# A change to a kernel

A Trainium2 kernel in raw Bass. Each change is traced through the code before it is run; then its result is given, and at the end why.

## The inputs

From the reference program:

~~~python
D_MODEL = 1024
BATCH = 1
SEQ = 256
DEPTH = 2
DEC_BATCH = 1
DEC_SEQ = 256
PAST_LEN = 128
N_EVEN = (DEPTH + 1) // 2
N_ODD = DEPTH // 2
ALPHA = (2.0 * DEPTH) ** 0.25
BETA = (8.0 * DEPTH) ** -0.25
LN_EPS = 1e-5
D_FF = 2816
CONV_W = 4
CONV_PAD_LEFT = 2
ML_WIDTH = D_MODEL
ML_HEADS = 4
ML_DH = ML_WIDTH // ML_HEADS
ML_QKV_BLOCK = 4
ML_NBLK = ML_WIDTH // ML_QKV_BLOCK
ML_CHUNK = 128
LRU_WIDTH = D_MODEL
LRU_BLOCKS = 16
LRU_BDIM = LRU_WIDTH // LRU_BLOCKS
LRU_C = 8.0
HG_HEADS = 8
HG_DH = 128
HG_WIDTH = HG_HEADS * HG_DH
HG_CHUNK = 16
RET_HEADS = 4
RET_DK = 256
RET_DV = 256
RET_QK_WIDTH = RET_HEADS * RET_DK
RET_WIDTH = RET_HEADS * RET_DV
RET_CHUNK = 128
ROPE_BASE = 10000.0
EVEN_SIZES = [ML_WIDTH, ML_WIDTH, LRU_WIDTH, LRU_WIDTH]
ODD_SIZES = [HG_WIDTH] * 5 + [RET_QK_WIDTH, RET_QK_WIDTH, RET_WIDTH, RET_WIDTH]
EVEN_IN = sum(EVEN_SIZES)
ODD_IN = sum(ODD_SIZES)
kernel_name = 'hybrid_bidir_mlstm_rglru_hgrn2_retnet_encoder'
~~~

The reference program's inputs, by name, type and shape:

~~~text
x_prompt: float32 [1, 256, 1024]
x_sample: float32 [1, 256, 1024]
ffn_a_w_in: float32 [2, 1024, 5632]
ffn_a_w_out: float32 [2, 2816, 1024]
ffn_b_w_in: float32 [2, 1024, 5632]
ffn_b_w_out: float32 [2, 2816, 1024]
ln_g: float32 [2, 3, 1024]
ln_b: float32 [2, 3, 1024]
ev_w_in: float32 [1, 1024, 4096]
ev_w_out: float32 [1, 2048, 1024]
ml_conv_w: float32 [1, 4, 1024]
ml_conv_b: float32 [1, 1024]
ml_wq: float32 [1, 256, 4, 4]
ml_wk: float32 [1, 256, 4, 4]
ml_wv: float32 [1, 256, 4, 4]
ml_w_ig: float32 [1, 2, 3072, 4]
ml_b_ig: float32 [1, 2, 4]
ml_w_fg: float32 [1, 2, 3072, 4]
ml_b_fg: float32 [1, 2, 4]
ml_norm_g: float32 [1, 1024]
lru_conv_w: float32 [1, 4, 1024]
lru_conv_b: float32 [1, 1024]
lru_w_a: float32 [1, 2, 16, 64, 64]
lru_b_a: float32 [1, 2, 1024]
lru_w_x: float32 [1, 2, 16, 64, 64]
lru_b_x: float32 [1, 2, 1024]
lru_lambda: float32 [1, 2, 1024]
od_w_in: float32 [1, 1024, 9216]
od_w_out: float32 [1, 2048, 1024]
hg_lb_logits: float32 [2, 1024]
hg_norm_g: float32 [1, 1024]
ret_norm_g: float32 [1, 1024]
~~~

## The kernel

This version passes the check below. Parts that the changes do not touch are left out, as marked.

~~~python
from contextlib import ExitStack
import concourse.bass as bass
import numpy as np
from concourse import mybir
F32 = mybir.dt.float32
F32R = mybir.dt.float32r
U8 = mybir.dt.uint8
ALU = mybir.AluOpType
ACT = mybir.ActivationFunctionType
P = 128
SEQS, L = 2, 256
T = SEQS * L
SB = L // P
NB = SEQS * SB
D = 1024
KD = D // P
FF = 2816
FT = FF // P
KH = FT // 2
DEPTH = 2
# ... lines 21 to 27 stand in the diff
EV_SLOTS, OD_SLOTS = 5 * KD, 10 * KD
NH = 4
HT = 2
HG = 8
LEVELS = 7
# ... lines 33 to 53 left out
def build(nc, a):
    off = [(nc.sbuf_base + 63) // 64 * 64]
    def at(name, shape, dt, where):
        return nc.alloc_sbuf_tensor_at(name, shape, dt, offset=where)
# ... lines 58 to 62 left out
    def sb(name, shape, dt=F32, area=off):
        t = at("sb_" + name, shape, dt, area[0])
# ... lines 65 to 85 left out
    raw = sb("raw", [P, 2, D])
    wh = sb("wh", [P, 2, D], F32R)
    wl = sb("wl", [P, 2, D], F32R)
# ... lines 89 to 103 left out
    h_at = fa[0]
    h = sb("h", [P, 2, KH, T], F32R, fa)
    tsum = [at(f"sb_tsum{n}", [P, KQ4, L], F32, h_at + ((n // 2) * KH + KH - 4 + 2 * (n % 2)) * T * 4) for n in range(4)]
    lt_at = free + 2 * FT * T * 4
# ... lines 108 to 113 left out
    lt = at("sb_lt", [P, 4, T], F32, lt_at)
# ... lines 115 to 118 left out
    wgp = sb("wgp", [P, KD, 4 * NH, 4], F32, ca)
    wgr = sb("wgr", [P, 2, KD, 4 * NH], F32, ca)
    wkr = sb("wkr", [P, KD, 4, 4], F32, ca)
    assert ca[0] <= h_at
    A_AT = ((0, 1, 2, 3), (8, 9, 10, 11))
# ... lines 124 to 129 stand in the diff
    def groups(i):
        p = i % 2
        return (src[:, A_AT[p][A11]:A_AT[p][A11] + 1, :], two(S2, S3), two(A_AT[p][A12], S1), two(A_AT[p][A22], S4))
# ... lines 133 to 139 stand in the diff
    yB = ma[0]
    yhB = sb("yhB", [P, KD, T], F32R, ma)
    ylB = sb("ylB", [P, KD, T], F32R, ma)
    q_all = at("sb_q_all", [P, KD, T], F32, free)
    k_all = at("sb_k_all", [P, KD, T], F32, free + KD * T * 4)
    tmp = ma[0]
    va = [tmp]
    vT = sb("vT", [P, NB, D], F32, va)
    e0 = [ev_area[0] - 4 * T * 4]
    thT = at("sb_thT", [P, SB, ROWS], F32, e0[0] + 2048)
    den = at("sb_den", [P, SB, 4], F32, e0[0] + 3072)
    rden = at("sb_rden", [P, SB, 4], F32, e0[0] + 3072 + 64)
# ... lines 152 to 182 left out
    gst = at("sb_gst", [P, KD, T], F32, yB + KD * T * 4)
    vst = at("sb_vst", [P, KD, NB, P], F32, yB)
# ... lines 185 to 225 left out
    with ExitStack() as ctx:
# ... lines 227 to 232 left out
        hi_done, lo_done, w_used = sem("hi_done"), sem("lo_done"), sem("w_used")
# ... lines 234 to 245 left out
        silu_done, glu_done, h_done = sem("silu_done"), sem("glu_done"), sem("h_done")
        a_in, a22_in = [sem("a_in0"), sem("a_in1")], [sem("a22_in0"), sem("a22_in1")]
        s13_done, s2_done, s4_done = sem("s13_done"), sem("s2_done"), sem("s4_done")
# ... lines 249 to 252 left out
        t_sum, t_hi, t_lo = sem("t_sum"), sem("t_hi"), sem("t_lo")
# ... lines 254 to 288 left out
        stages_ffn = [n0 for kind, n0, _ in stages if kind == "ffn"]
# ... lines 290 to 320 left out
        class Slot:
            def __init__(self, n0, i, per, j, home=None):
                self.half, self.par = n0 // 2 + (per // 2) * i + j // 2, j % 2
                self.n = 2 * self.half + self.par
                self.raw, self.wh, self.wl = home[self.par] if home else (t[:, self.par, :] for t in (raw, wh, wl))
# ... lines 326 to 333 stand in the diff
        def loads(fi, i):
            return 16 * ((NS + 1 - i % 2) // 2 * fi + i // 2 + 1)
        def last_of(c, p):
            i = CHUNKS[c][1] - 1
            return i if i % 2 == p else i - 1
# ... lines 339 to 345 left out
        def _(sync):
# ... lines 347 to 349 left out
                sync.dma_start(sl.raw[:, 0:kt * P], w).then_inc(raw_in[sl.par], 16)
            def stream(w, first, n, kt, n0, begun=0):
                with sync.Fori(begun // 2, n // 2) as i:
                    for j in range(2):
                        load(slot_of(w, first + 2 * i + j), kt, Slot(n0, i, 2, j))
# ... lines 355 to 362 stand in the diff
                    after = None
                if after:
                    sync.wait_ge(hi_done, after.n + 3)
# ... lines 366 to 371 stand in the diff
                    sync.wait_ge(lo_s[3], G - 1)
                sync.dma_start(src_c[:, (at_ + 3) * T:(at_ + 4) * T], w[:, 3 * T:4 * T]).then_inc(a22_in[p], 16)
            def ffn(fi, n0, begun):
                def fs(f):
                    return ffn_slot(n0, f)
                def plain(f):
# ... lines 378 to 387 stand in the diff
                        sync.dma_start(t[:], a[name]).then_inc(const_in, 16)
                    sync.dma_start(con[:], a["con"][:, 0:NC - P]).then_inc(const_in, 16)
                for c, (i0, i1) in enumerate(CHUNKS):
                    for i in range(i0, i1):
                        pair_in(fi, i)
                    for j in range(2):
                        sync.wait_ge(lo_s[2], NS * fi + last_of(c, j) + 1)
                        out((OUT0, OUT1)[c] + j)
                    if c == 0:
                        for f in range(OUT0 + 2, OUT1):
# ... lines 398 to 411 left out
            sync.dma_start(raw[:, 0, 0:D // 2], first[:, 0:D // 2]).then_inc(first_in, 16)
            sync.dma_start(raw[:, 0, D // 2:D], first[:, D // 2:D]).then_inc(raw_in[0], 16)
# ... lines 414 to 419 left out
            for j in range(2, 4):
                load(slot_of(a["w_in"], j), KD, ffn_slot(0, j))
            for kind, n0, fi in stages:
                if kind == "ffn":
                    ffn(fi, n0, 4 if n0 == 0 else 0)
                elif kind == "even":
                    def slot(j):
                        load(slot_of(a["w_ev"], j), KD, Slot(n0, 0, 2, j))
                    for t in range(KD):
# ... lines 429 to 435 left out
                        if t == 0:
                            sync.wait_ge(w_used, n0 + 2)
# ... lines 438 to 449 left out
                else:
                    for j in range(4):
                        load(slot_of(a["w_od"], j), KD, Slot(n0, 0, 2, j))
                    sync.wait_ge(w_used, n0 + 2)
                    sync.dma_start(odc[:], a["odc"]).then_inc(late_in, 16)
                    stream(a["w_od"], 0, OD_SLOTS, KD, n0, begun=4)
                    stream(a["w_odo"], 0, KD, KD, n0 + OD_SLOTS)
            for q in range(SEQS):
                m = SEQS * (len(stages) - 1) + q
                for k in range(KD):
                    if q == 1:
                        sync.wait_ge(x_act, len(BY_ACT) * m + k + 1)
                    elif k in BY_ACT:
# ... lines 463 to 468 left out
        def _(pool):
            pool.sem_inc(lo_done, 2)
            def lo(kt, sl):
                pool.wait_ge(hi_done, sl.n + 3)
                n = kt * P
                pool.tensor_tensor(sl.wl[:, 0:n], sl.raw[:, 0:n], sl.wh[:, 0:n].bitcast(F32),
                                   ALU.subtract).then_inc(lo_done, 1)
            def los(n, kt, n0, last, begun=False, ln=None, where=None):
                if begun:
                    lo(kt, Slot(n0, 0, 2, 2))
                with pool.Fori(int(begun), n // 2 - 1) as i:
                    for j in range(1, 3):
                        lo(kt, Slot(n0, i, 2, j, where))
                lo(kt, Slot(n0, n // 2 - 1, 2, 1, where))
                if last:
                    if ln is not None:
                        pool.wait_ge(sq_done, KD * ln + KD - 2)
                    if where:
                        pool.wait_ge(lo_done, Slot(n0, n // 2 - 1, 2, 1).n + 3)
                    lo(last, Slot(n0, n // 2 - 1, 2, 2))
            def low_of_x(n, q, tiles):
                g = SEQS * n + q
                for k in tiles:
# ... lines 492 to 494 left out
                    pool.tensor_tensor(xl[:, k, part(q)], x[:, k, part(q)], xh[:, k, part(q)].bitcast(F32),
                                       ALU.subtract).then_inc(xl_pool, 1)
            def centre(ln, q=0):
# ... lines 498 to 500 left out
                for k in SUB_POOL:
                    pool.tensor_tensor(x[:, k, part(q)], x[:, k, part(q)], mean,
                                       ALU.subtract).then_inc(sub_pool, 1)
            for q in range(SEQS):
                low_of_x(0, q, LOW_POOL)
            for st, (kind, n0, fi) in enumerate(stages):
                more = st < len(stages) - 1
                if kind == "ffn":
                    pool.wait_ge(lo_done, n0 + OUT0 + 2)
                    for f in range(OUT0, OUT1 + 1):
                        lo(KH, ffn_slot(n0, f))
                    los(KD, KH, n0 + OUT1, KD if more else 0, ln=st, where=OUT_HOME)
                elif kind == "even":
                    for j in range(2, 5):
                        lo(KD, Slot(n0, 0, 2, j))
# ... lines 516 to 526 left out
                    lo(KD, Slot(n0, 0, 2, EV_POOL))
                    with pool.Fori((EV_POOL + 1) // 2, EV_SLOTS // 2 - 1) as i:
                        for j in range(2):
                            lo(KD, Slot(n0, i, 2, j))
                    for j in range(EV_SLOTS - 2, EV_SLOTS + 1):
                        lo(KD, Slot(n0, 0, 2, j))
                    los(KD, KD, n0 + EV_SLOTS, KD if more else 0, ln=st)
                else:
                    los(OD_SLOTS, KD, n0, KD, begun=True)
# ... lines 536 to 545 left out
        def _(pe):
            pe.sem_inc(w_used, 2)
            def proj_late(bank, kt, sl, rh, rl, between=()):
# ... lines 549 to 559 left out
                mm.then_inc(w_used, 1)
            def proj(bank, kt, sl, rh, rl, start=True, stop=True, ks=None):
# ... lines 562 to 571 left out
                if end == kt:
                    mm.then_inc(w_used, 1)
# ... lines 574 to 577 left out
            def of_x(bank, sl, ks=None):
                proj(bank, KD, sl, x_h, x_l, ks=ks)
            def of_x_late(bank, sl):
                proj_late(bank, KD, sl, x_h, x_l)
            def pair(banks, sls, n, rest=None):
# ... lines 583 to 636 left out
                first_low(KD - 1).then_inc(w_used, 1)
# ... lines 638 to 641 left out
                mm.then_inc(w_used, 1)
            def first_pair():
# ... lines 644 to 701 left out
                mm.then_inc(w_used, 1)
# ... lines 703 to 706 left out
                mm.then_inc(w_used, 1)
            def product(p, i, fi, bank, start, first=False):
                G, b, t_ = NS * fi + i, BLOCK[p], {5: T1, 7: T3, 6: T2, 4: T4}.get(p)
                pe.wait_ge(hi_s[GROUP[p]], G + 1)
                pe.wait_ge(lo_s[GROUP[p]], G + 1)
                if first and t_ is not None:
                    pe.wait_ge(t_lo, 4 * fi + t_ + 1)
                out = ps[:, bank, 0:L]
# ... lines 715 to 722 left out
                    pe.matmul(out, w_l, x_h_, start=False, stop=False, skip_group_check=True)
                    mm = pe.matmul(out, w_h, x_l_, start=False, stop=k == KQ4 - 1,
                                   skip_group_check=True)
                if p in p_mm:
                    mm.then_inc(p_mm[p], 1)
# ... lines 728 to 736 stand in the diff
                    product(1, i, fi, 4 + 2 * (i % 2), True)
                def p4(i):
                    pe.wait_ge(seed2, NS * fi + i + 1)
                    product(4, i, fi, 4 + 2 * (i % 2), False, i == 0)
                def p3(i):
                    pe.wait_ge(c22, NS * fi + i + 1)
                    product(3, i, fi, 2 * (i % 2) + 1, False)
                def p6(i):
# ... lines 745 to 751 stand in the diff
                    product(7, i, fi, 5 + 2 * (i % 2), True, i == 0)
                def p2(i):
                    pe.wait_ge(seed1, NS * fi + i + 1)
                    product(2, i, fi, 2 * (i % 2), False)
                def p5(i):
                    pe.wait_ge(seed2, NS * fi + i + 1)
                    product(5, i, fi, 2 * (i % 2) + 1, False, i == 0)
                for i in range(i0, i1):
                    p1(i)
                    if i > i0:
                        p4(i - 1)
                        p3(i - 1)
                        p6(i)
                        p7(i)
                    else:
                        p7(i)
                        p6(i)
                    p2(i)
                    p5(i)
                p4(i1 - 1)
                p3(i1 - 1)
# ... lines 773 to 776 left out
            def ffn_in(fi, n0, st, rest):
                def fs(f):
                    return ffn_slot(n0, f)
                pe.wait_ge(glu_done, FT * fi + 2)
                if st == 0:
# ... lines 782 to 788 stand in the diff
                    if m == 0:
                        pe.wait_ge(c21, NS * fi + last_of(0, 0) + 1)
                    elif m == 1:
                        pe.wait_ge(e_out, NS * fi + last_of(0, 0) + 1)
                    else:
                        pe.wait_ge(half_out, KD * fi + m - 1)
                    if m == 0:
                        pe.wait_ge(h_done, FT * fi + KH - 1)
                        proj(4, KH, fs(OUT0), h_h, h_l, ks=(0, KH - 1))
                        pe.wait_ge(h_done, FT * fi + KH)
                        proj(4, KH, fs(OUT0), h_h, h_l, ks=(KH - 1, KH))
                    else:
                        proj(4 + m % 2, KH, fs(OUT0 + m), h_h, h_l)
                seven(fi, *CHUNKS[1])
                pe.wait_ge(c21, NS * fi + last_of(1, 0) + 1)
                pe.wait_ge(e_out, NS * fi + last_of(1, 0) + 1)
            def out_phase(ln, n0, kt, rh, rl, late, where=None):
                def tiles(i, first=False):
                    for b in range(2):
                        pe.wait_ge(y_done, YN * ln + (2 if first else 2 * i + b + 1))
                        proj(4 + b, kt, Slot(n0, i, 2, b, where), rh(first and b == 0), rl,
                             ks=(0, kt - late) if first else None)
                    if first:
                        for b in range(2):
                            proj(4 + b, kt, Slot(n0, i, 2, b, where), rh(b == 0), rl, ks=(kt - late, kt))
# ... lines 814 to 817 left out
                for b in range(2):
                    pe.wait_ge(y_done, YN * ln + b + 3)
                    proj_late(4 + b, kt, Slot(n0, 1, 2, b, where), rh(False), rl, {2: centre} if b == 0 else {})
# ... lines 821 to 824 left out
                proj(4, kt, Slot(n0, last, 2, 0, where), rh(False), rl)
                def half(q, first, end):
                    sl = Slot(n0, last, 2, 1, where)
# ... lines 828 to 835 left out
                def sums(q, bank, src, start):
                    return pe.matmul(ps[:, bank[q], part(q)], cn("mean_d"), src[:, part(q)], start=start, stop=not start)
# ... lines 838 to 845 left out
                sl = Slot(n0, last, 2, 1, where)
# ... lines 847 to 858 left out
                half(1, 4, kt).then_inc(w_used, 1)
# ... lines 860 to 862 left out
            def head_var(c, bank, src):
                pe.wait_ge(rsq_done, c + 1)
                pe.wait_ge(hv_done, c + 1)
                pe.matmul(ps[:, bank, :], cn("mean_256"), src, start=True, stop=True).then_inc(hvar_mm, 1)
# ... lines 867 to 1029 left out
            def odd(n0, st, rest):
# ... lines 1031 to 1144 left out
                def scores(r, bank):
                    for q in range(SEQS):
                        for sb_ in range(SB):
                            for z in range(HT):
                                o = q * L + sb_ * P
                                mm = pe.matmul(ps[:, bank + q, sb_ * L:(sb_ + 1) * L], rk[:, r % 2, z, o:o + P],
                                               rq[:, r % 2, z, q * L:(q + 1) * L], start=z == 0, stop=z == HT - 1)
                    mm.then_inc(rqk_mm, 1)
                def values(r, bank):
                    pe.wait_ge(ratt_done, r + 1)
                    for z in range(HT):
                        for q in range(SEQS):
                            for sb_ in range(SB):
                                mm = pe.matmul(ps[:, bank + z, q * L:(q + 1) * L], vst[:, HT * r + z, q * SB + sb_, :],
# ... lines 1159 to 1205 left out
            for st, (kind, n0, fi) in enumerate(stages):
                if kind == "ffn":
# ... lines 1208 to 1211 left out
                    def ffn_y(fresh):
                        def tile(k):
                            if fresh and k in (0, KH - 1):
                                pe.wait_ge(h_done, FT * (fi + 1) - (k == 0))
                            return h_h(k)
                        return tile
                    rest = out_phase(st, n0 + OUT1, KH, ffn_y, h_l, 1, OUT_HOME)
# ... lines 1219 to 1236 left out
        def _(act):
            def split(kt, sl, free_at=None):
                act.wait_ge(raw_in[sl.par], 16 * (sl.half + 1))
                act.wait_ge(w_used, sl.n + 1 if free_at is None else free_at)
                act.activation(sl.wh[:, 0:kt * P], sl.raw[:, 0:kt * P], ACT.Copy).then_inc(hi_done, 1)
            def ln_and_exp():
                act.preload_act_table_set("natural_log_exp_and_others")
            def used(sl):
                act.wait_ge(w_used, sl.n + 3)
# ... lines 1246 to 1257 left out
            def ffn(fi, n0, nxt, ln):
                def fs(f):
                    return ffn_slot(n0, f)
                def silu_plain(j, bank):
                    used(fs(2 * j))
                    act.wait_ge(glu_done, FT * fi + j + 1)
                    act.activation(sg[:, j % 2, :], ps[:, bank, :], ACT.Silu).then_inc(silu_done, 1)
# ... lines 1265 to 1271 stand in the diff
                        if g in (0, 2):
                            act.wait_ge(a_in[p], count)
                        if g == 1:
                            act.wait_ge(s2_done, G + 1)
                        elif g == 2:
                            act.wait_ge(s13_done, G + 1)
                        elif g == 3:
                            act.wait_ge(a22_in[p], count)
                            act.wait_ge(s4_done, G + 1)
                        if i == i0:
                            used(fs(last_slot - 1 + g // 2))
                        elif g == 0:
                            act.wait_ge(p_mm[1], G)
                        elif g == 1:
                            act.wait_ge(p_mm[6], G)
                            act.wait_ge(p_mm[7], G)
                        elif g == 2:
                            act.wait_ge(p_mm[5], G)
                        else:
                            act.wait_ge(p_mm[3], G)
                        lo_, hi_at = GROUP_AT[g]
                        act.activation(hi[:, lo_:hi_at, :], groups(i)[g], ACT.Copy).then_inc(hi_s[g], 1)
                    def copy1(i):
                        act.wait_ge(p_mm[1], NS * fi + i + 1)
                        if i in (0, 1):
                            act.wait_ge(glu_done, FT * fi + i + 3)
# ... lines 1298 to 1303 left out
                    def copy_e(i):
                        G, p = NS * fi + i, i % 2
                        act.wait_ge(p_mm[7], G + 1)
                        if G >= 2:
                            act.wait_ge(c21, G - 1)
                            act.wait_ge(c22, G - 1)
                        act.activation(e_s[:, p, :], ps[:, 5 + 2 * p, 0:L], ACT.Copy).then_inc(e_out, 1)
                    def silu(i):
                        j, p = tile_of(i), i % 2
                        act.wait_ge(p_mm[3], NS * fi + i + 1)
                        act.wait_ge(glu_done, FT * fi + j + 1)
                        act.activation(sg[:, j % 2, :].rearrange("p (s t) -> p s t", s=SEQS),
                                       ps[:, 2 * p:2 * p + 2, 0:L], ACT.Silu).then_inc(silu_done, 1)
                    def high(i):
                        j = tile_of(i)
                        act.wait_ge(glu_done, FT * fi + j + 3)
                        act.activation(h[:, 0, j % KH, :], hf[:, j % 2, :], ACT.Copy).then_inc(hh_done, 1)
                    split_hi(0, i0)
                    split_hi(1, i0)
                    if plain:
# ... lines 1324 to 1330 stand in the diff
                            silu(i - 1)
                        split_hi(3, i)
                        copy2(i)
                        if i > i0:
                            high(i - 1)
                        copy_e(i)
                        if i < i1 - 1:
                            split_hi(1, i + 1)
                    act.wait_ge(p_mm[7], NS * fi + i1)
                    split(KH, fs(outs_))
                    silu(i1 - 1)
                    high(i1 - 1)
                    act.wait_ge(p_mm[3], NS * fi + i1)
# ... lines 1344 to 1358 stand in the diff
                if ln == 0:
                    constants()
                out_splits(n0 + OUT1, KH, nxt, ln, 2, OUT_HOME)
            def out_splits(n0, kt, nxt, ln, begun=1, where=None):
                def squares(k):
# ... lines 1364 to 1367 left out
                for j in range(begun, 5):
                    split(kt, Slot(n0, 0, 2, j, where))
# ... lines 1370 to 1373 left out
                with act.Fori(2, KD // 2 - 1) as i:
                    for j in range(1, 3):
                        split(kt, Slot(n0, i, 2, j, where))
                        squares(2 * i + j - 2)
                split(kt, Slot(n0, KD // 2 - 1, 2, 1, where))
                squares(KD - 3)
                if nxt:
                    split(KD, Slot(n0, KD // 2 - 1, 2, 2))
                squares(KD - 2)
            def layer_norm(ln):
# ... lines 1384 to 1402 left out
                def tile(q, k):
# ... lines 1404 to 1411 left out
                    elif more:
# ... lines 1413 to 1426 left out
                if more:
                    split(KD, Slot(stages[ln + 1][1], 0, 2, 1))
# ... lines 1429 to 1448 left out
            def even(n0):
# ... lines 1450 to 1491 left out
                def gates(t, which=(0, 1)):
                    for g in which:
# ... lines 1494 to 1523 left out
                early = (1, 2)
# ... lines 1525 to 1714 left out
            act.activation(wh[:, 0, 0:D // 2], raw[:, 0, 0:D // 2], ACT.Copy).then_inc(first_hi, 1)
            act.wait_ge(raw_in[0], 16)
            act.activation(wh[:, 0, D // 2:D], raw[:, 0, D // 2:D], ACT.Copy).then_inc(hi_done, 1)
            for q in range(SEQS):
                for k in range(KD):
                    act.wait_ge(x_in[q][k // 2], 16)
                    act.activation(xh[:, k, part(q)], x[:, k, part(q)], ACT.Copy).then_inc(xh_done, 1)
                    if q == 1 and k == 1:
                        split(KD, Slot(0, 0, 2, 1))
            for st, (kind, n0, fi) in enumerate(stages):
# ... lines 1725 to 1727 left out
                elif kind == "even":
# ... lines 1729 to 1735 left out
        def _(dve):
            steps = [0]
            def step(ins, n=None):
                steps[0] += 1
                ins.then_inc(step_done, 1)
                dve.wait_ge(step_done, steps[0] + loop[0])
            loop = [0]
            class passes:
                def __init__(self, var, n, per):
                    self.var, self.n, self.per = var, n, per
                def __enter__(self):
                    loop[0], self.at = self.per * self.var, steps[0]
                def __exit__(self, *_):
                    assert steps[0] - self.at == self.per, (steps[0] - self.at, self.per)
                    steps[0] += self.per * (self.n - 1)
                    loop[0] = 0
            def constants():
# ... lines 1753 to 1756 left out
                dve.tensor_tensor(lb[:, 0, :], l0, lb[:, 2, :], ALU.subtract)
                dve.tensor_tensor(lb[:, 1, :], l1, lb[:, 2, :], ALU.subtract).then_inc(prep_d, 1)
# ... lines 1759 to 1778 left out
            def ffn(fi, n0, st):
                def fs(f):
                    return ffn_slot(n0, f)
                def lo(f):
                    sl = fs(f)
                    dve.wait_ge(lo_done, sl.n + 2)
                    dve.wait_ge(hi_done, sl.n + 3)
                    dve.tensor_tensor(sl.wl[:, 0:D], sl.raw[:, 0:D], sl.wh[:, 0:D].bitcast(F32),
                                      ALU.subtract).then_inc(lo_done, 1)
                def t_low(n):
                    dve.wait_ge(t_hi, 4 * fi + n + 1)
                    dve.tensor_tensor(tt[:, 1, n, :, :], tsum[n][:], tt[:, 0, n, :, :].bitcast(F32),
                                      ALU.subtract).then_inc(t_lo, 1)
                def plain(j, bank):
                    dve.wait_ge(silu_done, FT * fi + j + 1)
                    dve.wait_ge(w_used, fs(2 * j + 1).n + 3)
                    if j >= 2:
                        dve.wait_ge(h_done, FT * fi + j - 1)
                    dve.scalar_tensor_tensor(hf[:, j % 2, :], sg[:, j % 2, :], 0.5, ps[:, bank, :], ALU.mult,
                                             ALU.mult).then_inc(glu_done, 1)
                    dve.wait_ge(glu_done, FT * fi + j + 3)
                    h_j = h[:, 0, j % KH, :]
                    step(dve.tensor_copy(h_j, hf[:, j % 2, :]))
                    dve.tensor_tensor(h[:, 1, j % KH, :], hf[:, j % 2, :], h_j.bitcast(F32),
                                      ALU.subtract).then_inc(h_done, 1)
                def s13(i):
                    p, G = i % 2, NS * fi + i
                    if G:
                        dve.wait_ge(lo_s[2], G)
                        dve.wait_ge(lo_s[1], G)
                    count = loads(fi, i)
                    dve.wait_ge(a_in[p], count)
                    dve.wait_ge(a22_in[p], count)
                    A = A_AT[p][0]
                    dve.tensor_tensor(src[:, S3:S1 + 1, :], src[:, A + A21:A + A21 + 1, :].to_broadcast([P, 2, T]),
                                      src[:, A + A11:A + A22 + 1:A22 - A11, :], ALU.add).then_inc(s13_done, 1)
                def s2(i):
                    dve.wait_ge(s13_done, NS * fi + i + 1)
                    if NS * fi + i:
                        dve.wait_ge(s4_done, NS * fi + i)
                    dve.tensor_tensor(src[:, S2, :], src[:, S1, :], src[:, A_AT[i % 2][A11], :],
                                      ALU.add).then_inc(s2_done, 1)
                def s4(i):
                    dve.wait_ge(s2_done, NS * fi + i + 1)
                    if NS * fi + i:
                        dve.wait_ge(lo_s[3], NS * fi + i)
                    dve.tensor_tensor(src[:, S4, :], src[:, S2, :], src[:, A_AT[i % 2][A12], :],
                                      ALU.add).then_inc(s4_done, 1)
                def split_low(g, i):
                    dve.wait_ge(hi_s[g], NS * fi + i + 1)
                    a_, b_ = GROUP_AT[g]
                    dve.tensor_tensor(low[:, a_:b_, :], groups(i)[g], hi[:, a_:b_, :].bitcast(F32),
                                      ALU.subtract).then_inc(lo_s[g], 1)
                def up_second(i):
                    G, p = NS * fi + i, i % 2
                    dve.wait_ge(p_mm[5], G + 1)
                    dve.wait_ge(e_out, G + 1)
                    dve.wait_ge(glu_done, FT * fi + tile_of(i) + 1)
                    dve.tensor_tensor(up[:, p, L:T], ps[:, 2 * p + 1, 0:L], e_s[:, p, :], ALU.add).then_inc(c22, 1)
                def up_first(i):
                    G, p = NS * fi + i, i % 2
                    dve.wait_ge(p_mm[4], G + 1)
                    dve.tensor_tensor(up[:, p, 0:L], ps[:, 4 + 2 * p, 0:L], e_s[:, p, :], ALU.add).then_inc(c21, 1)
                def glu(i):
                    G, p, j = NS * fi + i, i % 2, tile_of(i)
                    dve.wait_ge(silu_done, FT * fi + j + 1)
                    dve.wait_ge(c21, G + 1)
                    dve.wait_ge(c22, G + 1)
                    dve.wait_ge(h_done, FT * fi + j - 1)
                    dve.scalar_tensor_tensor(hf[:, j % 2, :], sg[:, j % 2, :], -0.5, up[:, p, :], ALU.mult,
                                             ALU.mult).then_inc(glu_done, 1)
                def h_low(i):
                    j = tile_of(i)
                    dve.wait_ge(hh_done, NS * fi + i + 1)
                    dve.tensor_tensor(h[:, 1, j % KH, :], hf[:, j % 2, :], h[:, 0, j % KH, :].bitcast(F32),
                                      ALU.subtract).then_inc(h_done, 1)
                def half_add(m):
# ... lines 1856 to 1873 stand in the diff
                            up_first(i - 1)
                        if i < i1 - 1:
                            s13(i + 1)
                            s2(i + 1)
                        if i > i0:
                            glu(i - 1)
                        split_low(3, i)
                        if i > i0:
                            h_low(i - 1)
                        if i < i1 - 1:
                            split_low(1, i + 1)
                    up_second(i1 - 1)
                    up_first(i1 - 1)
                    glu(i1 - 1)
                    h_low(i1 - 1)
                if st == 0:
                    dve.wait_ge(xh_done, SEQS * KD)
                else:
                    dve.wait_ge(x_act, len(BY_ACT) * SEQS * st)
# ... lines 1893 to 1917 stand in the diff
                s2(CHUNKS[1][0])
                half_add(KD - 2)
                seven(*CHUNKS[1])
            def residual(ln, n0):
# ... lines 1922 to 1925 left out
                for k in range(2):
                    dve.wait_ge(w_used, done(0, k))
# ... lines 1928 to 1930 left out
                dve.tensor_tensor(x[:, 0, :], x[:, 0, :], c, ALU.subtract)
                step(dve.tensor_tensor(x[:, 1, :], x[:, 1, :], c, ALU.subtract))
# ... lines 1933 to 1936 left out
                def from_c(x_k):
                    return dve.tensor_tensor(x_k, x_k, c, ALU.subtract)
                def add(x_k, b, used):
                    dve.wait_ge(w_used, used)
# ... lines 1941 to 1962 left out
            def layer_norm(ln, slots):
                more = ln < len(stages) - 1
                own_, zero = KD - len(SUB_POOL), ps[:, VAR_BANK[0], part(1)]
                def last(q):
# ... lines 1967 to 1969 left out
                    else:
                        dve.wait_ge(w_used, slots + 2)
                    dve.tensor_tensor(x7, x7, ps[:, 5 - q, part(q)], ALU.add).then_inc(y_done, 1)
                def variance(q):
# ... lines 1974 to 1978 left out
                    dve.scalar_tensor_tensor(lt[:, 3, part(q)], ps[:, VAR_BANK[q], part(q)], EPS, lt[:, 0, part(q)],
                                             ALU.add, ALU.subtract).then_inc(var_in, 1)
                def sub(q, k):
# ... lines 1982 to 1984 left out
                    elif k == 0 and more:
                        dve.wait_ge(msq_done, SEQS * ln + 2)
                    elif k == 0:
                        dve.wait_ge(mean_ev, ln + 2)
                    dve.tensor_tensor(x_k, x_k, ps[:, MEAN_BANK[q], part(q)], ALU.subtract).then_inc(sub_done, 1)
# ... lines 1990 to 2029 left out
            def low_of_x(n, q, k):
# ... lines 2031 to 2034 left out
                dve.tensor_tensor(xl[:, k, part(q)], x[:, k, part(q)], xh[:, k, part(q)].bitcast(F32),
                                  ALU.subtract).then_inc(xl_dve, 1)
            def head_eps(c, bank, r):
                dve.wait_ge(hvar_mm, c + 1)
                dve.tensor_scalar(r, ps[:, bank, :], EPS, None, ALU.add).then_inc(hvar_in, 1)
            def head_norm(c, v, r, g, tile, z_, yh, yl):
                dve.wait_ge(hrstd_done, 2 * c + 2)
                step(dve.tensor_tensor(v, v, r[:, None, :].to_broadcast([P, HT, T]), ALU.mult))
                for z in range(HT):
                    ins = dve.scalar_tensor_tensor(v[:, z, :], v[:, z, :], vc(g, tile + z), z_[:, z, :], ALU.mult,
                                                   ALU.mult)
                step(ins)
                y_h = yh[:, bass.ds(tile, HT), :]
                step(dve.tensor_copy(y_h, v))
                dve.tensor_tensor(yl[:, bass.ds(tile, HT), :], v, y_h.bitcast(F32),
                                  ALU.subtract).then_inc(mix_done, 1)
# ... lines 2051 to 2053 left out
            def conv(src, dst, w, b, t):
                for j in range(4):
                    wj = vc(w, KD * j + t)
                    if j:
                        ins = dve.scalar_tensor_tensor(dst[:], src[:, :, j:j + L], wj, dst[:], ALU.mult, ALU.add)
                    elif b:
                        ins = dve.tensor_scalar(dst[:], src[:, :, 0:L], wj, vc(b, t), ALU.mult, ALU.add)
                    else:
                        ins = dve.tensor_scalar(dst[:], src[:, :, 0:L], wj, None, ALU.mult)
                    if j < 3:
                        step(ins)
                return ins
            def even(n0):
# ... lines 2067 to 2075 left out
                def scans(t):
                    for q in range(SEQS):
                        c = slice(q * L, (q + 1) * L)
                        dve.tensor_tensor_scan(ix[:, 0, c], la[:, 0, c], root[:, 0, c], 0.0, ALU.mult, ALU.add)
                        ins = dve.tensor_tensor_scan(ix[:, 1, c][:, ::-1], la[:, 1, c][:, ::-1],
                                                     root[:, 1, c][:, ::-1], 0.0, ALU.mult, ALU.add)
                    ins.then_inc(scan_done, 1)
                    dve.wait_ge(scan_done, t + 1)
                def recurrent_out(t):
# ... lines 2085 to 2091 left out
                    dve.tensor_tensor(ylB[:, t, :], out[:], yhB[:, t, :].bitcast(F32),
                                      ALU.subtract).then_inc(mix_done, 1)
# ... lines 2094 to 2104 left out
                def lo(j):
                    sl = Slot(n0, 0, 2, j)
                    if j == 5:
                        dve.wait_ge(lo_done, sl.n + 2)
                    dve.wait_ge(hi_done, sl.n + 3)
                    dve.tensor_tensor(sl.wl[:, 0:D], sl.raw[:, 0:D], sl.wh[:, 0:D].bitcast(F32), ALU.subtract).then_inc(lo_done, 1)
# ... lines 2111 to 2148 left out
                def scan(dst, d0, d1, op0, op1):
                    for d in range(2):
# ... lines 2151 to 2153 left out
                        ins = dve.tensor_tensor_scan(way(dst[r, :]), d0(r, way), way(d1[r, :]), 0.0, op0, op1)
# ... lines 2155 to 2157 left out
                dve.scalar_tensor_tensor(gi[:], ps[0:ROWS, 4, 0:L], gb[0:ROWS, 0:1], g2[:], ALU.add,
                                         ALU.subtract).then_inc(g_done, 1)
# ... lines 2160 to 2172 left out
                def early_out(f):
                    n = ev_at(f"f{f}")
                    dve.wait_ge(w_used, Slot(n0, 0, 2, n).n + 3)
# ... lines 2176 to 2184 left out
                for h in range(NH):
                    for d, E in enumerate((Ef, Eb)):
                        dve.wait_ge(mb_mm, 4 * h + 3 + d)
                        for q in range(SEQS):
# ... lines 2189 to 2195 left out
                            ins = dve.scalar_tensor_tensor(E[:, q, L:L + P], ps[:, 2 + d, o:o + P], part,
                                                           tri[:, m:m + P], ALU.add, ALU.min)
                        ins.then_inc(t_done, 1)
# ... lines 2199 to 2201 left out
                    for d, E in enumerate((Ef, Eb)):
# ... lines 2203 to 2207 left out
                        ins = dve.tensor_reduce(den[:, d, 2 * d:2 * d + 2], E[:, :, L:L + P], mybir.AxisListType.X,
# ... lines 2209 to 2215 left out
                    for q in range(SEQS):
                        dve.tensor_scalar(att[:, q, 0, :], Eb[:, q, 0:L], r(1, 0, q), None, ALU.mult)
                        ins = dve.tensor_scalar(att[:, q, 1, :], Ef[:, q, 0:L], r(0, 1, q), None, ALU.mult)
                    step(ins)
                    for q in range(SEQS):
                        dve.scalar_tensor_tensor(att[:, q, 0, 0:P], Ef[:, q, L:L + P], r(0, 0, q), att[:, q, 0, 0:P],
                                                 ALU.mult, ALU.add)
                        ins = dve.scalar_tensor_tensor(att[:, q, 1, P:L], Eb[:, q, L:L + P], r(1, 1, q),
                                                       att[:, q, 1, P:L], ALU.mult, ALU.add)
                    ins.then_inc(att_done, 1)
# ... lines 2226 to 2239 left out
            def odd(n0):
# ... lines 2241 to 2260 left out
                def out_of(h):
# ... lines 2262 to 2265 left out
                    dve.tensor_tensor(ylA[:, h, :], ho[:], yhA[:, h, :].bitcast(F32),
                                      ALU.subtract).then_inc(mix_done, 1)
# ... lines 2268 to 2272 left out
                def value_centre(r):
                    for z in range(HT):
                        v = vst[:, HT * r + z, :, :]
                        ins = dve.tensor_tensor(v, v, vmean[:, :, None].to_broadcast([P, NB, P]), ALU.subtract)
# ... lines 2277 to 2317 left out
                def rope(r, bank, dst, done, j):
                    dve.wait_ge(w_used, Slot(n0, 0, 2, j).n + 3)
                    t1, t2 = seqs(ps[:, bank, :]), seqs(ps[:, bank + 1, :])
                    co, si = (v[:, None, :].to_broadcast([P, SEQS, L]) for v in (cos, sin))
                    for k, (t_, v) in enumerate(((t1, co), (t2, si), (t1, si), (t2, co))):
                        ins = dve.tensor_tensor(seqs(rt[:, k, :]), t_, v, ALU.mult)
# ... lines 2324 to 2327 left out
                def early_out(r, z):
                    dve.wait_ge(w_used, Slot(n0, 0, 2, od_ret(r, 4 + z) if r < NH - 1 else od_ret(r, z)).n + 3)
# ... lines 2330 to 2338 left out
                def ret(r):
                    c, more = NH + r, r < NH - 1
                    dve.wait_ge(rqk_mm, r + 1)
                    for st in range(SB):
                        o = 2 * L + 3 * P * r + P * (1 - st)
                        at = 4 if r == 0 else 6
                        ins = dve.tensor_tensor(ratt[:, :, st, :], ps[:, at:at + 2, st * L:(st + 1) * L],
                                                odc[:, None, o:o + L].to_broadcast([P, SEQS, L]), ALU.mult)
                    ins.then_inc(ratt_done, 1)
# ... lines 2348 to 2367 left out
            def first_lows():
                def lo(par, c0, c1, done):
                    c = slice(c0, c1)
                    dve.tensor_tensor(wl[:, par, c], raw[:, par, c], wh[:, par, c].bitcast(F32),
                                      ALU.subtract).then_inc(done, 1)
# ... lines 2373 to 2383 left out
            dve.sem_inc(glu_done, 2)
# ... lines 2385 to 2437 left out
def _layout(v):
# ... lines 2439 to 2472 left out
    f, at = odo[0::2], 5 + 7 * HG - 1
# ... lines 2474 to 2515 left out
~~~

## The check

Each version is built for the chip and then run in the instruction-level simulator with its race detector on. The run must end, and the outputs must be finite and agree with the reference within bounds. A version can fail by a data race, a semaphore race, a deadlock, NaN or inf, wrong values, a read of memory that it has not written, or a refusal by the build. The simulator fills memory that was never written with NaN and refuses most reads of bytes that still belong to an earlier tile. The race detector takes semaphore waits and drains, with what follows from them, as order. Queue order serves between TensorE's matmuls and transposes, except in the row-tile case below; on another engine it does not order a compute instruction's write after an earlier compute instruction's read, whatever the distance. It also counts as data races, when nothing orders them, two engines on one PSUM bank and 32-partition quadrant, reads included; two matmuls from different row tiles of one tiling mode into one bank and quadrant; and two Pool instructions in which different Q7 cores both read or both write the same 16 partitions, the cores being counted from each operand's start partition. A wait on an engine's compute instruction covers its earlier compute instructions. Most reads of SBUF or PSUM bytes last written under another tensor's name are refused, padding included.

## Change 1, to the kernel above

~~~diff
--- before.py
+++ after.py
@@ -21,7 +21,7 @@
 ALPHA = (2.0 * DEPTH) ** 0.25
 EPS = 1e-5
 KQ4 = KD // 2
-PLAIN = 3
+PLAIN = 2
 CHUNKS = ((0, KH - PLAIN), (KH - PLAIN, FT - PLAIN))
 NS = FT - PLAIN
 OUT0, OUT1 = 2 * PLAIN, 2 * PLAIN + KD
@@ -124,6 +124,7 @@
     A11, A21, A12, A22 = range(4)
     S2, S3, S1, S4 = range(4, 8)
     src_c, hi_c, low_c = (t[:].rearrange("p b c -> p (b c)") for t in (src, hi, low))
+    raw_h = at("sb_raw_h", [P, 2, D], F32, h_at + 3 * T * 4)
     def two(a, b):
         v = src[:, a:b + 1:b - a, :] if b > a else src[:, a:b - 1:b - a, :]
         return v
@@ -133,7 +134,7 @@
     GROUP_AT = ((0, 1), (1, 3), (3, 5), (5, 7))
     BLOCK = {1: 0, 6: 1, 7: 2, 2: 3, 5: 4, 4: 5, 3: 6}
     GROUP = {1: 0, 6: 1, 7: 1, 2: 2, 5: 2, 4: 3, 3: 3}
-    T1, T3, T2, T4 = range(4)
+    T3, T2, T1, T4 = range(4)
     ma = [free]
     yhA = sb("yhA", [P, KD, T], F32R, ma)
     ylA = sb("ylA", [P, KD, T], F32R, ma)
@@ -326,8 +327,9 @@
         def home(raw0, raw1):
             return ((src_c[:, raw0 * T:], hi_c, low_c), (src_c[:, raw1 * T:], hi_c[:, 4 * T:], low_c[:, 4 * T:]))
         OUT_HOME = home(0, 8)
+        IN_HOME = ((raw_h[:, 0, :], hi_c, low_c), (raw_h[:, 1, :], hi_c[:, 4 * T:], low_c[:, 4 * T:]))
         def ffn_slot(n0, f):
-            where = None if f < 2 else home(0, 2) if f < 4 else home(8, 10) if f < OUT0 else OUT_HOME
+            where = None if f < 2 else IN_HOME if f < OUT0 else OUT_HOME
             return Slot(n0, f // 2, 2, f % 2, where)
         def tile_of(i):
             return i + PLAIN
@@ -355,8 +357,10 @@
             def pair_in(fi, i):
                 G, p = NS * fi + i, i % 2
                 w = slot_of(a["w_s"], G)
+                if i == 1:
+                    sync.wait_ge(w_used, ffn_slot(stages_ffn[fi], 1).n + 3)
                 if i in (0, 1):
-                    after = ffn_slot(stages_ffn[fi], 3 + 2 * i)
+                    after = ffn_slot(stages_ffn[fi], 1)
                 elif i in (CHUNKS[1][0], CHUNKS[1][0] + 1):
                     after = ffn_slot(stages_ffn[fi], OUT1 - 2 + i % 2)
                 else:
@@ -366,6 +370,7 @@
                     sync.wait_ge(lo_done, after.n + 3)
                 else:
                     sync.wait_ge(lo_s[2], G - 1)
+                    sync.wait_ge(s4_done, G - 1)
                 at_ = A_AT[p][0]
                 sync.dma_start(src_c[:, at_ * T:(at_ + 3) * T], w[:, 0:3 * T]).then_inc(a_in[p], 16)
                 if not after:
@@ -378,10 +383,9 @@
                     load(slot_of(a["w_in"], OUT0 * fi + f), KD, fs(f))
                 def out(f):
                     load(slot_of(a["w_out"], 2 * KD * fi + f - OUT0), KH, fs(f))
-                for f in range(begun, 4):
-                    plain(f)
-                for f in (4, 5):
-                    sync.wait_ge(w_used, fs(f - 4).n + 3)
+                for f in range(begun, OUT0):
+                    if f == 2:
+                        sync.wait_ge(w_used, n0 + 2)
                     plain(f)
                 if fi == 0:
                     for t, name in ((vec, "vec"), (w4, "w4"), (gb, "gb"), (sel, "sel")):
@@ -728,9 +732,7 @@
             def seven(fi, i0, i1):
                 def p1(i):
                     G = NS * fi + i
-                    if i == 1:
-                        pe.wait_ge(glu_done, FT * fi + 2 + 3)
-                    elif i == CHUNKS[1][0]:
+                    if i == CHUNKS[1][0] + 1:
                         pe.wait_ge(half_out, KD * fi + KD - 1)
                     if i > 1:
                         pe.wait_ge(c21, G - 1)
@@ -745,7 +747,7 @@
                     pe.wait_ge(seed1, NS * fi + i + 1)
                     product(6, i, fi, 4 + 2 * (i % 2), False, i == 0)
                 def p7(i):
-                    if i == CHUNKS[1][0]:
+                    if i == CHUNKS[1][0] + 1:
                         pe.wait_ge(half_out, KD * (fi + 1))
                     if i > 1:
                         pe.wait_ge(e_out, NS * fi + i - 1)
@@ -782,7 +784,7 @@
                     first_pair()
                 else:
                     pair((0, 1), (fs(0), fs(1)), st, rest)
-                for f, bank in ((2, 2), (3, 3), (4, 6), (5, 7)):
+                for f, bank in ((2, 2), (3, 3)):
                     of_x_late(bank, fs(f))
                 seven(fi, *CHUNKS[0])
                 for m in range(KD):
@@ -1265,7 +1267,7 @@
                 def hi_t(n):
                     act.wait_ge(t_sum, 4 * fi + n + 1)
                     act.activation(tt[:, 0, n, :, :], tsum[n][:], ACT.Copy).then_inc(t_hi, 1)
-                def seven(i0, i1, last_slot, outs_, plain=None):
+                def seven(i0, i1, last_slot, outs_, plain=None, early=None, later=None):
                     def split_hi(g, i):
                         G, p = NS * fi + i, i % 2
                         count = loads(fi, i)
@@ -1324,7 +1326,11 @@
                         silu_plain(*plain)
                     for i in range(i0, i1):
                         split_hi(2, i)
+                        if i == i0 and early:
+                            early()
                         copy1(i)
+                        if i == i0 and later:
+                            later()
                         if i < i1 - 1:
                             split_hi(0, i + 1)
                         if i > i0:
@@ -1344,15 +1350,10 @@
                     split(KH, fs(outs_ + 1))
                 for f in (2, 3):
                     split(KD, fs(f), n0 + 2)
-                hi_t(T1)
                 hi_t(T3)
                 silu_plain(0, 0)
                 hi_t(T2)
-                hi_t(T4)
-                split(KD, fs(4))
-                silu_plain(1, 2)
-                split(KD, fs(5))
-                seven(*CHUNKS[0], OUT0 - 1, OUT0, (2, 6))
+                seven(*CHUNKS[0], OUT0 - 1, OUT0, (1, 2), lambda: hi_t(T1), lambda: hi_t(T4))
                 for f in range(OUT0 + 2, OUT1):
                     split(KH, fs(f))
                 seven(*CHUNKS[1], OUT1 - 1, OUT1)
@@ -1856,18 +1857,28 @@
                     dve.wait_ge(w_used, fs(OUT0 + m).n + 3)
                     dve.scalar_tensor_tensor(x[:, m, :], x[:, m, :], ALPHA, ps[:, 4 + m % 2, :], ALU.mult,
                                              ALU.add).then_inc(half_out, 1)
-                def seven(i0, i1, plain_=None):
+                def seven(i0, i1):
                     split_low(0, i0)
                     split_low(1, i0)
-                    if i0:
+                    if i0 == 0:
+                        split_low(2, 0)
+                        t_sums(T1, T4)
+                        t_low(T1)
+                        s4(0)
+                        t_low(T4)
+                        split_low(0, 1)
+                        split_low(3, 0)
+                        plain(1, 3)
+                        s13(1)
+                        s2(1)
+                        split_low(1, 1)
+                    else:
                         half_add(KD - 1)
-                    for i in range(i0, i1):
+                    for i in range(max(i0, 1), i1):
                         if i > i0:
                             up_second(i - 1)
                         s4(i)
                         split_low(2, i)
-                        if i == i0 and plain_:
-                            plain(*plain_)
                         if i < i1 - 1:
                             split_low(0, i + 1)
                         if i > i0:
@@ -1893,25 +1904,28 @@
                     dve.wait_ge(x_dve, len(BY_DVE) * SEQS * st)
                 b11, b12 = x[:, 0:KQ4, part(0)], x[:, 0:KQ4, part(1)]
                 b21, b22 = x[:, KQ4:KD, part(0)], x[:, KQ4:KD, part(1)]
+                def t_sums(*which):
+                    for n in which:
+                        if n == T1:
+                            ins = dve.tensor_tensor(tsum[T1][:], b11, b12, ALU.subtract)
+                        elif n == T3:
+                            ins = dve.tensor_tensor(tsum[T3][:], b22, b12, ALU.subtract)
+                        elif n == T2:
+                            dve.wait_ge(t_sum, 4 * fi + T3 + 1)
+                            ins = dve.scalar_tensor_tensor(tsum[T2][:], tsum[T3][:], -1.0, b11, ALU.mult, ALU.subtract)
+                        else:
+                            dve.wait_ge(t_sum, 4 * fi + T2 + 1)
+                            ins = dve.scalar_tensor_tensor(tsum[T4][:], tsum[T2][:], -1.0, b21, ALU.mult, ALU.subtract)
+                        ins.then_inc(t_sum, 1)
                 lo(2)
-                dve.tensor_tensor(tsum[T1][:], b11, b12, ALU.subtract).then_inc(t_sum, 1)
-                dve.tensor_tensor(tsum[T3][:], b22, b12, ALU.subtract).then_inc(t_sum, 1)
+                t_sums(T3, T2)
                 lo(3)
-                dve.wait_ge(t_sum, 4 * fi + 2)
-                dve.scalar_tensor_tensor(tsum[T2][:], tsum[T3][:], -1.0, b11, ALU.mult, ALU.subtract).then_inc(t_sum, 1)
-                dve.wait_ge(t_sum, 4 * fi + 3)
-                dve.scalar_tensor_tensor(tsum[T4][:], tsum[T2][:], -1.0, b21, ALU.mult, ALU.subtract).then_inc(t_sum, 1)
-                t_low(T1)
                 t_low(T3)
                 plain(0, 1)
                 t_low(T2)
-                t_low(T4)
-                lo(4)
-                plain(1, 3)
                 s13(0)
                 s2(0)
-                lo(5)
-                seven(*CHUNKS[0], (2, 7))
+                seven(*CHUNKS[0])
                 for m in range(KD - 2):
                     half_add(m)
                 s13(CHUNKS[1][0])
~~~

### Trace

1. Hunks in order.
- `PLAIN = 2`: CHUNKS ((0,9),(9,20)), NS 20, OUT0 4, OUT1 12.
- `raw_h`: 8192 bytes at `h_at + 3*T*4`, F32.
- T order becomes T3, T2, T1, T4, touching `tsum`, `tt`, `t_sum`, `t_hi`, `t_lo`.
- `IN_HOME`: slots 2 and 3 take raw from `raw_h`.
- `pair_in`: `after` is slot 1; pair 1 waits on `w_used`; later pairs without `after` also wait on `s4_done`.
- Plain loads: slots 4 and 5 go; a `w_used` wait precedes slot 2.
- PE: the `glu_done` wait of p1(1) goes; the `half_out` waits move to i = 10; banks 6 and 7 leave the plain products.
- ACT: `early` and `later` hooks; the last plain silu is (1, 2).
- DVE: i = 0 unrolled, `t_sums` in two halves, `plain(1, 3)` moved.

2. Parity. NS is even, so G and i have the same parity. `loads(1,0)` = 16*(10+0+1) = 176, ten even pairs in the first ffn plus one. `loads(0,9)` = 16*5 = 80, for pairs 1,3,5,7,9. `last_of(0,0)` = 8, `last_of(0,1)` = 7, `last_of(1,0)` = 18, `last_of(1,1)` = 19. `tile_of(8)` = 10 = KH-1, so chunk 0 fills exactly eleven h tiles.

3. Does `raw_h` overlap live data? T*4 = 2048, so it covers h tiles 3 to 6 of plane 0. `tsum` n = 0..3 starts at flat tiles 7, 9, 18, 20, two tiles each. Plain tiles write tiles 0 and 1 of each plane. The first overwrite is high(1), tile 3. It waits for `glu_done` of tile 3, and DVE issued that glu after `lo(2)` and `lo(3)`, which waited on the ACT reads through `hi_done`. The overwrite is ordered after both readers.

4. Who fills `raw_h`, and over what? The DMA writes it under that name, and split and lo read the same name through `sl.raw`. For fi = 0, slots 2 and 3 are loaded at the start, and no printed line writes these bytes earlier. For later ffns, `sync.wait_ge(w_used, n0 + 2)` means slot n0-1 was consumed, since slot n gives n+3 from the initial 2. All PE reads of the old h or mixer outputs for that stage are then complete. Layer-norm scratch is written while h is still being read in an ffn output phase, which keeps it off h; its exact addresses are in omitted lines.

5. src reuse. Pair 0 writes tiles 0-3 after slot 1 is split; in later ffns the sync queue has also passed the n0+2 wait. Pair 1 writes tiles 8-11 after slot 1 is consumed. At i = 2 the wait is `lo_s[2] >= 1`. Now split_low(2,0) stands before s4(0), which still reads A12, tile 2. Does the DMA run over it? The new `sync.wait_ge(s4_done, G - 1)` asks for 1, which is s4(0). At i = 11 the same form asks for s4(9). Tile 3 waits on `lo_s[3]`.

6. Chunk border. Pair 9 has p = 1 and `after` = slot 11, whose raw is at tile 8; pair 10 has slot 10 at tile 0. Both homes match. A22 tiles 11 and 3 were last read at i = 7 and 8, and slot 11's split comes after PE consumed h tile 10, so after all of DVE's chunk 0. `out(4)` waits lo_s[2] >= 9 for tiles 0-2 and `out(5)` waits 8 for tiles 8-10. In these trips s4 stands before split_low(2), so that wait covers it.

7. PSUM at the border. Chunk 0 ends on i = 8, banks 4 and 5. m = 0 waits c21 >= 9 and m = 1 waits e_out >= 9, both for i = 8. i = 9 uses banks 6, 7, 2, 3, untouched by the half outputs. p1(10) writes bank 4 after half_out 7 (m = 6), and p7(10) writes bank 5 after half_out 8. The final waits ask for 19, i = 18, the last user of banks 4 and 5. Banks 6 and 7 of i = 19 are read before h_done reaches FT*(fi+1), for which the first output pair waits before any later bank is used.

8. Removed p1(1) wait. It protected banks 6 and 7 from plain tile 2, which no longer exists. Banks 0,1 and 2,3 hold tiles 0 and 1. copy1(0) waits glu_done 3 and copy1(1) waits 4 (base 2), so bank 3 has been read by plain(1) before reseeding.

9. T values. DVE increments t_sum for T3, T2, T1, T4, giving 1 to 4. T2 waits 1 and T4 waits 2. ACT converts in that order, and t_low follows it. PE waits: p7(0) 1, p6(0) 2, p5(0) 3, p4(0) 4. The algebra is unchanged. x is not altered until half_add, which needs PE results made from these sums. T1 and T4 lie in h plane 1, tiles 7-10, first overwritten by h_low at i = 5, after p5(0) and p4(0) were fed.

10. Deadlock at i = 0? ACT runs hi_t(T3), silu 0, hi_t(T2), split_hi(0,0), (1,0), silu_plain(1,2), split_hi(2,0), hi_t(T1), copy1(0), hi_t(T4), split_hi(0,1), split_hi(3,0), copy2(0), copy_e(0), split_hi(1,1). DVE runs split_low 0, 1, 2, the sums, t_low(T1), s4(0), t_low(T4), split_low(0,1), split_low(3,0), plain(1), s13(1), s2(1), split_low(1,1). hi_t(T1) needs t_sum 3, available once split_low(2,0) has passed. copy1(0) needs p1(0), fed by group 0 alone, and glu 3 from plain(0). split_hi(3,0) needs s4_done 1, already issued. split_hi(1,1) needs s2_done 2 and p6(0), p7(0). p6(0) needs seed1 from copy1(0). copy2's own lines are partly omitted; its PE inputs for i = 0 are available. No cycle appears.

11. Next trip: up_second(0) waits p5(0), whose T1 and group 2 are ready. PE's p4(0) and p3(0) follow p1(1), which needs hi_s[0] = 2, lo_s[0] = 2: done. split_hi(0,2) needs pair 2, whose waits (1, 1) are met, and p1(1). silu(0) needs p3(0), which needs c22 = 1. glu(0) follows. The trip closes.

12. WAR on the sums: s13(1) rewrites S3 and S1 after lo_s[2] >= 1 and lo_s[1] >= 1; s2(0) stands before both. s2(1) waits s4_done >= 1, so S2 is free. s4(1) waits lo_s[3] >= 1. In plain(1), hf[:,1] and sg[:,1] have no intervening user; glu(0) waits h_done >= 1 before rewriting hf[:,0].

13. hi and low reuse: slot 2 uses tiles 0,1 and slot 3 tiles 4,5. Groups 0,1 wait for slot 2 and groups 2,3 for slot 3 through `last_slot` = 3. Pool starts at lo_done n0+6, exactly after slot 3. Increments of lo_done from DVE and Pool stay ordered.

14. Weighing. Counts, parities, banks and the reordered first trip all close. The riskiest new access is the `raw_h` DMA over old h bytes, closed by `sync.wait_ge(w_used, n0 + 2)`; next is A12 against pair 2, closed by the `s4_done` wait. What remains open is omitted code, such as the host layout following PLAIN and the exact overlays of mixer buffers. The forecast is a pass.

Verdict before the run: it passes the check (chance of passing: 82 in 100).

### Result

The version passed the check. It also gave the right result on a Trainium2 chip.

## Why change 1 passed

A near version failed with a data race:

~~~text
RaceCondition: Single-core race (core 0)
READ(sb_src_71) without proper synchronization with prior op WRITE(sb_src_71) that updates s_a_in0 to 32, but this READ only waited on s_a_in0 >= 16. The prior op is SDMA packets on HWDGE queue of SP (qSPDynamicHW) engines 0,1,2,3,4,5,6,7,8,9,10,11,12,13,14,15 (#22 on engine 0).
Prior Instruction I-184 :  SP DMACopy wait:S[s_lo_s2]>=1 out=[dt.float32@sb_src_71_set:[[6144, 128], [1, 1536]]] in=[dt.float32@w_s_set+524288:[[2048, 128], [1, 1536]]] queue=qSPDynamicHW mode=Copy oob_is_err=True cce_op=AluOpType.bypass single_packet=False ant_dge_precooked=True  update:S[s_a_in0]+=16
[cut]
~~~

From that version to this one:

~~~diff
--- before.py
+++ after.py
@@ -371,4 +371,5 @@
                 else:
                     sync.wait_ge(lo_s[2], G - 1)
+                    sync.wait_ge(s4_done, G - 1)
                 at_ = A_AT[p][0]
                 sync.dma_start(src_c[:, at_ * T:(at_ + 3) * T], w[:, 0:3 * T]).then_inc(a_in[p], 16)
~~~

The easiest place to break is pair 2's load over pair 0. `pair_in` for G = 2 writes `src` tiles 0 to 2. Tile 2 is `A_AT[0][A12]`, which `s4(0)` still reads.

Before the change, `s4(i)` stood ahead of `split_low(2, i)` in DVE's loop, so `sync.wait_ge(lo_s[2], G - 1)` covered that read. The new i = 0 block puts `split_low(2, 0)` first and `s4(0)` after `t_low(T1)`. Now `lo_s[2] >= 1` can be met while `s4(0)` has not read. `sync.wait_ge(s4_done, G - 1)` asks for 1, which only `s4(0)` supplies.

The near version lacks exactly that line. Its message shows the pair-2 load, waiting only for `wait:S[s_lo_s2]>=1`, writing 1536 elements per partition (three tiles), against a read that had waited only on `s_a_in0 >= 16`. The message does not name the reader; `s4(0)` is the likely one.

The deciding rule, from the task's check and the message, is that a semaphore wait must order the overwrite after the read. The Trainium skill's DMA page agrees that the sequencer waits before dispatch and the DMA engines themselves do not. For i >= 1 the loop keeps `s4(i)` before `split_low(2, i)`, so the older wait is enough there.

The trace in hindsight. The forecast was right. Step 5 decided it: it asked whether pair 2 could overwrite tile 2 before `s4(0)` read it, and closed that with the `s4_done` wait, which the near version's race confirms as necessary.

One phrase in step 2 is false: "chunk 0 fills exactly eleven h tiles". Chunk 0 runs i = 0 to 8 and fills nine, tiles 2 to 10; the two plain tiles make eleven.

Step 4 rested on left-out lines for the layer-norm scratch, and step 10 for `copy2`. The pass settles both doubts for the simulator, along with the input layout that follows `PLAIN`. The separate chip run gave the right result.

To carry over. When one iteration is peeled out of a loop and its instructions are reordered, list for each DMA that refills a buffer every reader of the old contents, and check that the awaited semaphore is still incremented after the last of them in the peeled order.
